# A change to a kernel

A Trainium2 kernel in Tile. Each change is traced through the code before it is run; then its result is given, and at the end why.

## The inputs

From the reference program:

~~~python
D_MODEL = 1024
BATCH = 1
SEQ = 256
DEPTH = 2
CHUNK = 64
Q_BLOCK = 128
MLA_HEADS = 8
Q_LORA = 384
KV_LORA = 256
QK_NOPE = 64
QK_ROPE = 32
V_HEAD = 64
ROPE_THETA = 10000.0
MLSTM_HEADS = 8
MLSTM_HEAD_DIM = 64
MLSTM_W = MLSTM_HEADS * MLSTM_HEAD_DIM
MLSTM_CONV = 4
D_FF = 2816
FFN_CONV = 3
MLA_W = MLA_HEADS * V_HEAD
IN_SIZES = (Q_LORA, KV_LORA, QK_ROPE,
            MLSTM_W, MLSTM_W, MLSTM_W, MLSTM_W,
            MLSTM_HEADS, MLSTM_HEADS,
            D_MODEL, D_MODEL)
IN_COLS = sum(IN_SIZES)
DEPTH_2 = 1
GRID_W = 64
CTX_LEN = 256
HEAD_DIM = D_MODEL // 16
A_HEADS = 4
B_HEADS = 4
C_HEADS = 8
A_WIDTH = A_HEADS * HEAD_DIM
B_WIDTH = B_HEADS * HEAD_DIM
C_WIDTH = C_HEADS * HEAD_DIM
MIX_WIDTH = A_WIDTH + B_WIDTH + C_WIDTH
HGRN_CHUNK = 16
HGRN_F_FLOOR = 1e-20
RWKV_W_RANK = 64
RWKV_A_RANK = 64
RWKV_G_RANK = 128
RWKV_LN_EPS = 64e-5
NA_WIN_ROWS = 8
NA_WIN_COLS = 16
NA_COL_BLOCK = 16
NA_KEY_COLS = NA_COL_BLOCK + NA_WIN_COLS
N_GROUPS = 4
D_EXPERT = 512
def setup_inputs(seed=0):
    out = dict(first_inputs(seed))
    for name, value in second_inputs(seed + 1).items():
        if name != "x":
            out[name + "_2"] = value
    return out
def setup_inputs(seed=0):
    import zlib
    import numpy as np
    out = dict(_drawn_inputs(seed))
    spreads = {}
    factors = {'norm_mix_w': 7.831,
     'q_norm_w': 8.0,
     'kv_norm_w': 8.0,
     'mlstm_conv_b': 23.409,
     'mlstm_head_norm_w': 8.0,
     'norm_ffn_w': 5.479,
     'ffn_conv_b': 5.765,
     'norm1_gain_2': 8.0,
     'norm2_gain_2': 40.008,
     'b_ada_2': 3.024,
     'hgrn_gn_gain_2': 64.0,
     'rwkv_w_up_2': 28.832,
     'rwkv_a0_2': 8.0,
     'rwkv_kk_scale_2': 200.0,
     'rwkv_k_a_2': 8.0,
     'rwkv_ln_gain_2': 200.0,
     'rwkv_ln_bias_2': 200.0,
     'na_q_gain_2': 64.0,
     'na_k_gain_2': 64.0,
     'na_rpb_2': 200.0,
     'b_router_group_2': 64.0,
     'b_router_expert_2': 64.0,
     'ctx_2': 4.313,
     'c_ctx_2': 6.004,
     'rwkv_w0_2': 8.0}
    for name, (base, spread) in spreads.items():
        noise = np.random.default_rng([zlib.crc32(name.encode()), seed]).standard_normal(out[name].shape)
        drawn = base * np.exp(spread * noise) if base else spread * noise
        out[name] = jnp.asarray(drawn.astype(out[name].dtype))
    for name, factor in factors.items():
        out[name] = (out[name] * factor).astype(out[name].dtype)
    return out
~~~

## The kernel

This version passes the check below. Parts that the changes do not touch are left out, as marked.

~~~python
import math
from contextlib import ExitStack, contextmanager, nullcontext
import numpy as np
import concourse.bass as bass
import concourse.tile as tile
from concourse import bass_isa, mybir
from concourse._compat import with_exitstack
F32 = mybir.dt.float32
F32R = mybir.dt.float32r
BF16 = mybir.dt.bfloat16
I32 = mybir.dt.int32
AF = mybir.ActivationFunctionType
OP = mybir.AluOpType
AX = mybir.AxisListType
PSUM = bass.MemoryType.PSUM
P = 128
T = 256
NEG = -1.0e30
PSUM_BUFS = {"d": 2, "a": 3, "y": 2, "f": 1}
RK_FIRST = (0, 4)
CX_RAW, CX_RATE = 4, 0.8
NA_AHEAD, NA_STEP = 2, 2
EW = {"ew0": 3, "ew1": 6, "ew2": 1}
SLOTS = ["ew0"] * 3 + ["hhi", "hlo", "late"] + ["ew1"] * 6 + ["raw"] * 3 + ["parts"] * 3 + ["ctx", "two", "ew2"]
OUT_RATES = (0.4, 1.0, 1.0, 0.5)
CX_AT = 3
HG, MID_FIRST, MID_BUFS, RK_SECOND = "fy", 3, 4, (3, 0)
# ... lines 28 to 36 left out
class Blocks:
    def __init__(self):
        self.flat, self.at, self.n = [], {}, 0
    def add(self, name, *parts):
        a = np.concatenate([np.ascontiguousarray(x) for p in parts for x in p], axis=1)
        assert a.dtype == np.float32
        self.at[name] = (self.n, a.shape[1])
        for c in range(0, a.shape[1], 2048):
            x = a[:, c : c + 2048]
            self.flat.append(x.ravel())
            self.n += x.size
    def array(self):
        return np.concatenate(self.flat)
def _tblk(w, cols=None, n=P):
    w = w if cols is None else w[:, cols]
    K, C = w.shape
    return [w[k * P : k * P + P, c : c + n] for c in range(0, C, n) for k in range(K // P)]
# ... lines 54 to 57 left out
def _ffn_order():
    seq, j = [], 0
    for g, n in enumerate(FFN_GROUPS):
# ... lines 61 to 67 left out
class Vecs:
    def __init__(self):
        self.parts, self.at, self.n = [], {}, 0
    def add(self, name, a):
        a = np.asarray(a, np.float32)
        if a.ndim == 1:
            a = a[:, None]
        if a.shape[0] < P:
            a = np.concatenate([a, np.zeros((P - a.shape[0], a.shape[1]), np.float32)])
        self.at[name] = (self.n, a.shape[1])
        self.parts.append(a)
        self.n += a.shape[1]
    def array(self):
        return np.ascontiguousarray(np.concatenate(self.parts, axis=1))
def _lat_cols():
    o = np.cumsum([0, 384, 256, 32, 512, 512, 512, 512, 8, 8, 1024, 1024])
    r = lambda i: list(range(o[i], o[i + 1]))
    z = lambda n: [-1] * n
# ... lines 86 to 95 stand in the diff
    c = Vecs()
    c.add("ident", np.eye(P))
    blk = np.zeros((P, P))
    blk[:64, :64] = 1
    blk[64:, 64:] = 1
    c.add("blk", blk)
    reset = np.ones((P, T))
    reset[:, ::64] = 0
    c.add("reset", reset)
    a, c = c, Vecs()
    inv = (np.float32(10000.0) ** (-np.arange(16, dtype=np.float32) / np.float32(16))).astype(np.float32)
    c.add("inv", np.tile(inv, 8))
    c.add("sgn", np.tile(np.repeat([-1.0, 1.0], 16), 4))
    rep = np.zeros((P, P))
    for p in range(64, 128):
# ... lines 111 to 122 stand in the diff
def _consts2():
    c = Vecs()
    t = np.arange(P)
    q = np.arange(T)
    invq = (np.float32(10000.0) ** (-np.arange(16, dtype=np.float32) / np.float32(16))).astype(np.float32)
    ang = np.concatenate([(q // 64).astype(np.float32)[:, None] * invq, (q % 64).astype(np.float32)[:, None] * invq], axis=1)
    c.add("nacos", np.tile(np.cos(ang).T, (4, 1)))
    c.add("nasin", np.tile(np.concatenate([-np.sin(ang).T, np.sin(ang).T]), (2, 1)))
    perm = np.zeros((P, P))
    perm[t, t ^ 32] = 1
    c.add("perm", perm)
# ... lines 134 to 138 left out
    c.add("down8", np.tile(8 - np.arange(8.0), (P, 1)))
    c.add("count32", np.tile(1 + np.arange(32.0), (P, 1)))
    e, c = c, Vecs()
    s, u = np.arange(64)[:, None], np.arange(64)[None, :]
# ... lines 143 to 148 left out
        same = s // (2 * b) == u // (2 * b)
# ... lines 150 to 153 left out
    qc, kc = t[:, None] % 64, np.arange(64)[None, :]
    w0 = np.clip(qc - 8, 0, 48)
    c.add("nawin", np.where((kc >= w0) & (kc < w0 + 16), 0.0, NEG))
    return k, r, e, n, c
def prep(inputs):
# ... lines 159 to 167 left out
    r = lambda i: np.arange(o[i], o[i + 1])
    first = np.cumsum((0,) + FFN_GROUPS)
    ffn = np.arange(5632).reshape(2, 22, P).transpose(1, 0, 2).reshape(-1)
    for l in range(2):
        s = str(l)
        win = np.concatenate([f["w_in"][l], np.zeros((1024, 1), np.float32)], axis=1)
        w.add("lat" + s, _by_rows(_tblk(win, np.array(_lat_cols()))))
# ... lines 175 to 187 left out
        v.add("qn" + s, _cols(f["q_norm_w"][l]))
        v.add("kvn" + s, _cols(f["kv_norm_w"][l]))
        v.add("cw" + s, np.concatenate([_cols(f["mlstm_conv_w"][l][j]) for j in range(4)], axis=1))
        v.add("cb" + s, _cols(f["mlstm_conv_b"][l]))
        gb = np.zeros((P, 1), np.float32)
# ... lines 193 to 227 left out
    v.add("nk", np.tile(g["na_k_gain"][0], 2))
    a["wup2"] = np.concatenate([g["rwkv_w_up"][0].reshape(P, 256), g["rwkv_a_up"][0].reshape(P, 256), g["rwkv_g_up"][0]], axis=1)
    rp = np.zeros((8, 15, 127), np.float32)
    rp[:, :, 48:79] = g["na_rpb"][0]
    st = rp.strides
# ... lines 233 to 250 left out
        self.pos, self.raw, self.c, self.b = 0, None, -1, -1
# ... lines 252 to 267 left out
class Net:
    def __init__(self, ctx, tc, A, vat, cat, out, dbg=None):
# ... lines 270 to 275 left out
        self.cp, self.ap, self.wp = pool("cp"), pool("ap"), pool("wp")
        self.pp = pool("pp", space=PSUM)
# ... lines 278 to 280 left out
        self.ones = self.cp.tile([P, P], F32, name="ones")
# ... lines 282 to 298 left out
    def tick(self):
        for e in list(self.bg):
            e[2] += e[1]
            while e[2] >= 1:
                e[2] -= 1
                if next(e[0], self) is self:
                    self.bg.remove(e)
                    break
# ... lines 307 to 309 left out
    def V(self, name, j=0, n=1):
        o, _ = self.vat[name]
        return self.vec[:, o + j : o + j + n]
    def C(self, name):
        g, o, n = self.cat[name]
        return self.kon[g][:, o : o + n]
    def uid(self, s):
        self.n += 1
        return f"{s}_{self.n}"
    def ps(self, tag):
        return self.pp.tile([P, 512], F32, tag=tag, bufs=PSUM_BUFS[tag], name=self.uid(tag))
    def tmp(self, cols, tag, dt=F32, bufs=2, rows=P):
        name = self.uid(tag)
        if cols in self.BUFS and rows == P:
            tag, bufs = f"t{cols}", self.BUFS[cols]
        return self.tp.tile([rows, cols], dt, tag=tag, bufs=bufs, name=name)
# ... lines 326 to 330 left out
        at = self.last.get(what)
        f = []
        with self.tc.issue_after(at) if at is not None and what in self.order else nullcontext():
            yield f
        self.last[what] = f[0].ins
    def load(self, src, pool=None, bufs=3):
        n = src.shape[-1]
        raw = (pool or self.wp).tile([P, 2048], F32, tag="raw", bufs=bufs, name=self.uid("raw"))
# ... lines 339 to 343 left out
        hi = self.wp.tile([P, 1024], F32R, tag="hi", bufs=3, name=self.uid("hi"))
# ... lines 345 to 351 left out
    def split(self, hi, lo, src, eng=None):
        self.nc.scalar.copy(hi, src)
        (eng or self.nc.vector).tensor_tensor(lo, src, hi.bitcast(F32), OP.subtract)
    def pair(self, pool, n, tag, bufs=1):
        return tuple(pool.tile([P, n, T], F32R, tag=tag + s, bufs=bufs, name=self.uid(tag + s)) for s in ("hi", "lo"))
    @staticmethod
    def parts(h, ks):
        return [(h[0][:, k, :], h[1][:, k, :]) for k in ks]
    def mm3(self, out, st, h, first=True, last=True):
# ... lines 361 to 367 left out
    def mm3n(self, outs, st, h, width, shared=True, first=True, last=True):
# ... lines 369 to 377 left out
    def proj(self, st, h, n=2):
        ps = self.ps("d")
        for c in range(n):
            self.mm3(ps[:, c * T : c * T + T], st, h)
        return ps
    def proj_steps(self, st, h, n=2):
        ps = self.ps("d")
# ... lines 385 to 390 left out
        ps = [self.ps("d") for _ in range(2)]
# ... lines 392 to 399 left out
        nc.scalar.activation(th, t, AF.Tanh, scale=0.5)
# ... lines 401 to 403 left out
    def ada(self, src, c, bias, mod, parts, pool=None):
        nc = self.nc
        for s in parts:
            for q in range(4 * s, 4 * s + 4):
                raw = self.load(src[q], pool, 3 if pool is None else CX_RAW)
# ... lines 409 to 415 left out
    def pin(self):
        self.tc.keep_in_program_order(self.nc.scalar.preload_act_table_set("natural_log_exp_and_others"))
    def rstd(self, out, ss, d, eps=None, pin=True):
        nc = self.nc
        if pin:
            self.pin()
        nc.scalar.activation(out, ss, AF.Ln, bias=(eps or self.eps6)[: out.shape[0]], scale=1.0 / d)
        nc.scalar.activation(out, out, AF.Exp, scale=-0.5)
    def two(self, tag=None):
        self.twos += 1
        return self.np.tile([P, 2, T], F32, tag=tag or ("twoa", "twob")[self.twos % 2], bufs=2, name=self.uid("two"))
# ... lines 427 to 442 left out
        ps = self.ps("f")
        self.sumsq(ps[:, :T], x, adds)
        r = self.sp.tile([P, T], F32, tag="rstd", name=self.uid("rstd"))
        self.rstd(r, ps[:, :T], 1024)
        return r
    def scaled(self, x, r, gain, shift):
        nc = self.nc
        hhi, hlo = self.pair(self.ap, 8, "h")
        for k in range(8):
# ... lines 452 to 455 left out
            a = nc.scalar.activation(hhi[:, k, :], t, AF.Identity, bias=shift[:, k : k + 1])
            if k == 0:
                self.normed = a.ins
            b = nc.vector.scalar_tensor_tensor(hlo[:, k, :], t, shift[:, k : k + 1], hhi[:, k, :].bitcast(F32), OP.add, OP.subtract)
        self.normed_v = b.ins
        return self.parts((hhi, hlo), range(8))
    def norm_mod(self, x, norm, scale, shift, adds=True):
        gain = self.np.tile([P, 8], F32, tag="gain", name=self.uid("gain"))
        self.nc.vector.scalar_tensor_tensor(gain, scale, 1.0, norm, OP.add, OP.mult)
        return self.scaled(x, self.rstd_x(x, adds), gain, shift)
    def norms(self, x, norm, scale, shift):
        nc, w = self.nc, self.V("fnw", 0, 8)
        gain, w2 = (self.np.tile([P, 8], F32, tag=t, name=self.uid(t)) for t in ("gain", "gw"))
        nc.vector.scalar_tensor_tensor(gain, scale, 1.0, norm, OP.add, OP.mult)
# ... lines 470 to 474 left out
        ps, pw = self.ps("f"), self.ps("a")
        self.sumsq(ps[:, :T], x, weighted=(pw[:, :T], w2))
        r, r2 = self.sp.tile([P, T], F32, tag="rstd", name=self.uid("rstd")), self.tmp(T, "rstd2")
        self.rstd(r2, pw[:, :T], 1024, eps2)
        self.rstd(r, ps[:, :T], 1024, pin=False)
# ... lines 480 to 483 left out
    def transpose(self, out, in_):
        k = in_.shape[0]
        self.nc.tensor.transpose(out, in_, self.C("ident")[:k, :k])
    def rope_tables(self, pool):
        nc = self.nc
        pi = self.tmp(T, "rpi", I32)
        nc.sync.dma_start(pi, self.A["pos"].to_broadcast([P, T]))
        ang, n, r = (self.tmp(T, "rp" + s) for s in "abc")
        nc.vector.tensor_copy(ang, pi)
        nc.vector.tensor_scalar(ang, ang, self.C("inv"), None, OP.mult)
        magic = 12582912.0
        nc.vector.tensor_scalar(n, ang, 1.0 / (2 * math.pi), magic, OP.mult, OP.add)
        nc.vector.tensor_scalar(n, n, magic, None, OP.subtract)
# ... lines 497 to 504 left out
        self.sin, self.cos, self.cs = (pool.tile([P, T], F32, name="rope" + s) for s in ("sin", "cos", "cs"))
        nc.scalar.activation(self.sin, r, AF.Sin)
        nc.vector.tensor_scalar(self.sin, self.sin, self.C("sgn"), None, OP.mult)
# ... lines 508 to 510 left out
        nc.scalar.activation(self.cos, n, AF.Sin)
        nc.vector.tensor_copy(self.cs[64:96, :], self.cos[64:96, :])
        nc.vector.tensor_copy(self.cs[96:128, :], self.sin[96:128, :])
    def mixer(self, l, mp, x, mod):
        nc = self.nc
        s = str(l)
        mt = lambda shape, name, dt=F32, tag=None: mp.tile([P] + shape, dt, tag=tag or name, name=self.uid(name))
        v2 = lambda ap: ap.rearrange("p (a t) -> p a t", a=2)
        h = self.norm_mod(x, self.V("nmix" + s, 0, 8), mod[:, 8:16], mod[:, 0:8])
        self.tick()
        if l == 0:
# ... lines 522 to 585 stand in the diff
            st = Stream(self, "cv" + s)
            cw = self.tmp(40, "cwh")
            nc.vector.tensor_scalar(cw, self.V("cw" + s, 0, 40), 0.5, None, OP.mult)
            for i in range(4):
                ps = self.proj(st, h)
                for c in range(2):
                    j = 2 * i + c
                    acc = self.tmp(T, "cacc")
                    src = ps[:, c * T : c * T + T]
                    nc.scalar.activation(acc, src, AF.Identity, bias=cw[:, 32 + j : 33 + j], scale=cw[:, 24 + j : 25 + j])
                    for d in (1, 2, 3):
# ... lines 597 to 602 left out
            for c in range(2):
                ps = self.ps("d")
                self.mm3n([ps[:, :T], ps[:, T:]], st, h, T)
                nc.scalar.copy(vm[:, :, c * T : c * T + T], v2(ps))
# ... lines 607 to 610 left out
        nc.scalar.activation(e1, e1, AF.Exp)
        nc.scalar.activation(e1, e1, AF.Ln, bias=self.one[:8])
        nc.vector.tensor_scalar(lf, gf, 0.0, None, OP.min)
        nc.vector.tensor_tensor(lf, lf, e1, OP.subtract)
        b = self.tmp(T, "bcum", bufs=1, rows=8)
        nc.vector.tensor_tensor_scan(b, self.C("reset")[:8], lf, 0.0, OP.mult, OP.add)
        ap = gi
        nc.vector.tensor_tensor(ap, gi, b, OP.subtract)
        cm = self.tmp(T, "cm", bufs=1, rows=8)
        nc.vector.tensor_tensor_scan(cm, self.C("resetn")[:8], ap, 0.0, OP.add, OP.max)
# ... lines 621 to 630 left out
        nc.vector.tensor_tensor(ch(nm), ch(cm), sml[:, 0:4].unsqueeze(2).to_broadcast([8, 4, 64]), OP.max)
        nc.vector.scalar_tensor_tensor(ng, nm, -1.0, b, OP.mult, OP.subtract)
# ... lines 633 to 635 left out
        nc.vector.memset(off, NEG)
# ... lines 637 to 641 left out
        for c in range(4):
            nc.vector.tensor_tensor(ch(rr[:, c * T : c * T + T]), ch(ap), ov[:, c, :].unsqueeze(2).to_broadcast([8, 4, 64]),
                                    OP.add)
        pm = self.ps("a")
        for k in range(2):
            for i in range(2):
                self.transpose(pm[:, (2 * k + i) * 8 : (2 * k + i) * 8 + 8], mrow[:, k * T + i * P : k * T + i * P + P])
        mcol = mt([2, 2, 8], "mcol")
        nc.vector.tensor_copy(mcol, pm[:, :32].rearrange("p (k i h) -> p k i h", k=2, i=2))
        guard = mt([2, 8], "guard")
        nc.scalar.activation(guard, mcol[:, 1], AF.Exp)
        conv = conv()
# ... lines 654 to 685 stand in the diff
            st = Stream(self, "gt" + s)
            for i in range(10):
                dst = sgo[:, 2 * i : 2 * i + 2, :] if i < 2 else sg[:, 2 * i - 4 : 2 * i - 2, :]
                nc.scalar.activation(dst, v2(self.proj(st, h)), AF.Tanh, scale=0.5)
                yield
        gates = gates()
        py = [self.ps("y") for _ in range(2)]
        den = mt([2, 8], "den")
        for hd in range(8):
            b0 = 64 * (hd % 2)
            pe = self.ps("a")
            for c in range(4):
                c0, nk = ((0, P), (P, T))[c // 2]
                nc.tensor.matmul(pe[64 * (c % 2) : 64 * (c % 2) + 64, c0 : c0 + nk], self.C("ident")[0:8, hd : hd + 1].to_broadcast([8, 64]),
                                 rr[:, c * T : c * T + nk], start=c < 2, stop=False, skip_group_check=True)
            for o in (0, 2 * P):
                nc.tensor.matmul(pe[:, o : o + P], self.identb, self.laterb, start=False, stop=True, skip_group_check=True)
            wgt = self.tmp(384, "wgt")
            nc.scalar.activation(wgt[:, :P], pe[:, :P], AF.Exp, bias=mcol[:, 0, 0, hd : hd + 1])
            nc.scalar.activation(wgt[:, P:], pe[:, P : 3 * P], AF.Exp, bias=mcol[:, 0, 1, hd : hd + 1])
            ps = self.ps("a")
            for i, (c0, nk) in enumerate(((0, P), (P, T))):
                nc.tensor.matmul(ps[:, c0 : c0 + nk], qk[b0 : b0 + 64, hd // 2, i * P : i * P + P],
                                 qk[b0 : b0 + 64, 4 + hd // 2, :nk], start=True, stop=True, skip_group_check=True)
            e = self.tmp(384, "esm")
            for i, (c0, nk) in enumerate(((0, P), (P, T))):
                nc.vector.scalar_tensor_tensor(e[:, c0 : c0 + nk], ps[:, c0 : c0 + nk], 0.125, wgt[:, c0 : c0 + nk], OP.mult,
                                               OP.mult, accum_out=den[:, i, hd : hd + 1])
            next(gates, None)
            self.pv(py, e, vm, hd)
            self.tick()
        d2 = self.tmp(16, "den2")
        dv = d2.rearrange("p (a b) -> p a b", a=2)
# ... lines 719 to 725 stand in the diff
        for i, hm in enumerate(hms):
            nc.vector.tensor_tensor(v8(hm), v8(py[i]), d2[:, 8 * i : 8 * i + 8].unsqueeze(2).to_broadcast([P, 8, 64]), OP.mult)
            sq = self.tmp(512, "hsq")
            nc.scalar.activation(sq, hm, AF.Square)
            nc.vector.tensor_reduce(ss[:, 8 * i : 8 * i + 8], v8(sq), AX.X, OP.add)
        for _ in gates:
            pass
        self.rstd(ss, ss, 64)
        for i, hm in enumerate(hms):
            nc.vector.tensor_tensor(v8(hm), v8(hm), ss[:, 8 * i : 8 * i + 8].unsqueeze(2).to_broadcast([P, 8, 64]), OP.mult)
            for j in range(4):
                self.transpose(pt[j // 2][:, (j % 2) * T + i * P : (j % 2) * T + i * P + P], hm[:, j * P : j * P + P])
        hn = self.tmp(4, "hnh")
        nc.vector.tensor_scalar(hn, self.V("hn" + s, 0, 4), 0.5, None, OP.mult)
# ... lines 740 to 749 stand in the diff
            for e in range(2):
                self.mm3(pa[:, e * T : e * T + T], st, yap)
                self.mm3(pb[:, e * T : e * T + T], st, ymp)
            ta, tb = self.tmp(512, "mga"), self.tmp(512, "mgb")
            fl = lambda ap: ap.rearrange("p a t -> p (a t)")
            nc.vector.scalar_tensor_tensor(ta, fl(sg[:, j : j + 2, :]), 1.0, pa, OP.add, OP.mult)
            nc.vector.scalar_tensor_tensor(tb, fl(sg[:, 8 + j : 10 + j, :]), 1.0, pb, OP.add, OP.mult)
            nc.vector.tensor_tensor(ta, ta, tb, OP.add)
            self.split(m[0][:, j : j + 2, :], m[1][:, j : j + 2, :], v2(ta))
            self.tick()
        gh = self.np.tile([P, 8], F32, tag="gh", name=self.uid("gh"))
        nc.vector.tensor_scalar(gh, mod[:, 16:24], 0.5, None, OP.mult)
        st = Stream(self, "wo" + s)
        mp_ = self.parts(m, range(8))
        for i in range(4):
            ps = self.proj(st, mp_)
# ... lines 766 to 768 left out
            self.tick()
    def pv(self, py, e, v, hd):
# ... lines 771 to 776 left out
        c = slice(hd * 64, hd * 64 + 64)
        k = dict(skip_group_check=True)
        nc.tensor.matmul(py[0][:, c], et[:, :P], v[:, 0, c], start=True, stop=True, **k)
        nc.tensor.matmul(py[1][:, c], et[:, P : 2 * P], v[:, 0, c], start=True, stop=False, **k)
        nc.tensor.matmul(py[1][:, c], et[:, 2 * P :], v[:, 1, c], start=False, stop=True, **k)
    def ffn(self, l, fp, x, mod, rk):
        nc = self.nc
        s = str(l)
        h = self.norm_mod(x, self.V("nffn" + s, 0, 8), mod[:, 32:40], mod[:, 24:32])
        if l == 0:
            with self.tc.issue_after(self.normed):
                self.cb2 = self.silu_row(self.A["c_l"])
        st = Stream(self, "ff" + s)
# ... lines 790 to 798 left out
        for op in _ffn_order():
            n += 1
            ps = new.pop(0) if new else self.ps("dy"[n // 2 % 2])
            if op[0] == "u":
# ... lines 803 to 806 left out
                for c in range(2):
# ... lines 808 to 810 left out
                    nc.scalar.activation(acc, src, AF.Identity, bias=self.V("fcb" + s, q), scale=self.V("fcw" + s, 88 + q))
                    for d in (1, 2):
                        nc.vector.scalar_tensor_tensor(acc[:, d:], src[:, : T - d], self.V("fcw" + s, (2 - d) * 44 + q), acc[:, d:],
# ... lines 814 to 818 left out
                hh, hl = (fp.tile([P, T], F32R, tag=n, bufs=9, name=self.uid(n)) for n in ("hidh", "hidl"))
                self.split(hh, hl, g, nc.gpsimd)
# ... lines 821 to 829 left out
            self.tick()
    def norm_heads(self, py, den, hi, lo, heads=slice(0, 8)):
        nc = self.nc
        h0, n = heads.start, heads.stop - heads.start
        vh = lambda ap: ap.rearrange("p (h v) -> p h v", h=n)
        rinv = self.tmp(16, "rinv")[:, : 2 * n].rearrange("p (a b) -> p a b", a=2)
        nc.vector.reciprocal(rinv, den[:, :, heads])
        pt = [self.ps("a") for _ in range(0, n, 4)]
        for i in range(2):
            yn = self.tmp(512, "yn")[:, : 64 * n]
            nc.vector.tensor_tensor(vh(yn), vh(py[i][:, 64 * h0 : 64 * (h0 + n)]), rinv[:, i].unsqueeze(2).to_broadcast([P, n, 64]), OP.mult)
            for j in range(n // 2):
                self.transpose(pt[j // 2][:, (j % 2) * T + i * P : (j % 2) * T + i * P + P], yn[:, j * P : j * P + P])
        for j, ps in enumerate(pt):
            c = slice(2 * j, min(2 * j + 2, n // 2))
            self.split(hi[:, c, :], lo[:, c, :], ps.rearrange("p (a t) -> p a t", a=2)[:, : c.stop - c.start, :])
    def setup(self):
        nc, A = self.nc, self.A
        t = lambda shape, name: self.ap.tile([P] + shape, F32, name=name)
# ... lines 849 to 857 left out
        t = lambda shape, name: lp.tile([P] + shape, F32, name=name)
        self.naK = t([4, T], "naK")
        self.naV = t([2, 512], "naV")
        nc.vector.memset(self.rkS, 0.0)
    def ada_of(self, parts, pool=None):
        A = self.A
        for p in parts:
            l, s = p // 6, (p % 6,)
            if l < 2:
                yield from self.ada(A["ada"][l], self.cb, self.V(f"adab{l}", 0, 48), self.mods[l], s, pool)
            else:
                yield from self.ada(A["ada2"], self.cb2, self.V("adab2", 0, 48), self.mod_l, s, pool)
    def first(self):
        nc, x = self.nc, self.x
# ... lines 872 to 877 stand in the diff
                    self.rope_tables(rp)
                for l in range(2):
                    self.part = 1
                    self.background(self.ada_of(ADA_PARTS[2 * l]), ADA_RATE[2 * l])
                    with self.pool(f"mix{l}") as mp, self.phase(f"m{l}", {256: 6, 384: 5, 512: 5}):
                        self.mixer(l, mp, x, self.mods[l])
                        self.drain()
                    self.dump(f"xmid{l}", x)
                    with self.pool(f"ffn{l}") as fp, self.pool(f"rkc{l}") as kp, self.phase(f"f{l}", {256: 8, 512: 4}):
                        self.consts("rk", kp)
# ... lines 888 to 891 left out
    def hgrn_gates(self, pres, lfs, ks):
        nc = self.nc
        parts = [self.tmp(512, "hga") for _ in pres]
        for f, a in zip(pres, parts):
            nc.scalar.activation(a, f, AF.Abs)
        self.pin()
        for a in parts:
            nc.scalar.activation(a, a, AF.Exp, scale=-1.0)
        for a in parts:
            nc.scalar.activation(a, a, AF.Ln, bias=self.one)
        for f, a, lf, k in zip(pres, parts, lfs, ks):
            nc.vector.scalar_tensor_tensor(lf, f, 0.0, a, OP.min, OP.subtract)
            nc.vector.tensor_tensor(a, lf, f, OP.subtract)
            nc.scalar.activation(k, a, AF.Exp)
            nc.vector.tensor_scalar(lf, lf, math.log(1e-20), None, OP.max)
    def na_norm(self, st, h, gain, out, rope, tag):
        nc = self.nc
        v2 = lambda ap: ap.rearrange("p (a t) -> p a t", a=2)
        sqs, qs, pss = [], [], []
        for _ in out:
            ps = (yield from self.proj_steps(st, h)) if rope else self.proj(st, h)
            sq = self.two("twoa").rearrange("p a t -> p (a t)") if rope else self.tmp(512, "nsq")
            nc.scalar.activation(sq, ps, AF.Square)
            pq = self.ps(tag)
            nc.tensor.matmul(pq, self.C("blk"), sq, start=True, stop=True)
            sqs.append(sq), qs.append(pq), pss.append(ps)
            if len(out) > 1:
                yield
        self.pin()
        for sq, pq in zip(sqs, qs):
            nc.scalar.activation(sq, pq, AF.Ln, bias=self.eps6, scale=1.0 / 64)
        for o, sq, ps in zip(out, sqs, pss):
            nc.scalar.activation(sq, sq, AF.Exp, scale=-0.5)
            if not rope:
                nc.vector.scalar_tensor_tensor(o, v2(ps), gain, v2(sq), OP.mult, OP.mult)
# ... lines 927 to 930 left out
            nc.tensor.matmul(pr, self.C("perm"), t, start=True, stop=True)
            n = o[0].shape[1] // T
            bc = lambda ap: ap.unsqueeze(1).to_broadcast([P, n, T])
            vn = lambda ap: ap.rearrange("p (a t) -> p a t", a=n)
            for i, q in enumerate(o):
                nc.vector.tensor_tensor(vn(q), vn(t[:, i * n * T : (i + 1) * n * T]), bc(self.C("nacos")), OP.mult)
            nc.vector.tensor_tensor(v2(t), v2(pr), self.C("nasin").unsqueeze(1).to_broadcast([P, 2, T]), OP.mult)
            for i, q in enumerate(o):
                nc.vector.tensor_tensor(q, q, t[:, i * n * T : (i + 1) * n * T], OP.add)
    def context(self, cxp, rp):
        nc, A = self.nc, self.A
        v2 = lambda ap: ap.rearrange("p (a t) -> p a t", a=2)
        with self.pool("cx") as cx, self.phase("c", {256: 6, 512: 5}):
# ... lines 944 to 948 left out
            for i, _ in enumerate(self.ada(A["ada2"], cc, self.V("adab2", 0, 48), self.mod_c, (0, 1), cx)):
# ... lines 950 to 996 left out
    def hgrn_ctx(self, cx, h, st):
# ... lines 998 to 1004 left out
        pv = self.ps("a")
# ... lines 1006 to 1020 left out
        ps = self.ps("a")
# ... lines 1022 to 1028 left out
    def rwkv(self, rp, j, m, lat):
        nc = self.nc
        v2 = lambda ap: ap.rearrange("p (a t) -> p a t", a=2)
        ti = lambda shape, tag, bufs=1: rp.tile([P] + shape, F32, tag=tag, bufs=bufs, name=self.uid(tag))
        bc2 = lambda ap: ap.unsqueeze(1).to_broadcast([P, 2, T])
        nk = 2 if lat else 1
        mk, mv = m[f"k{j}"], m[f"v{j}"]
        up = ti([3 * T] if lat else [2 * T], "up")
        nc.scalar.dma_start(up, self.A["wup2"][:, : 3 * T if lat else 2 * T])
        sq = self.tmp(T, "ksq")
        nc.scalar.activation(sq, mk, AF.Square, scale=self.V("kk_scale", j))
        ps = self.ps("a")
# ... lines 1041 to 1043 left out
        nc.scalar.activation(sq, sq, AF.Ln, scale=2.0**16)
        nc.scalar.activation(sq, sq, AF.Exp, scale=-0.5)
# ... lines 1046 to 1057 left out
        kt, at = ti([2, T], "kt"), ti([2, T], "at")
# ... lines 1059 to 1062 left out
        before = lambda d: slice(0, 64) if d == 0 else slice(1, 65)
# ... lines 1064 to 1068 left out
        for d in range(2):
            pa = self.ps("a")
# ... lines 1071 to 1082 left out
        nc.scalar.activation(cum, cum, AF.Exp, scale=-1.0)
# ... lines 1084 to 1094 left out
            kds = self.sp.tile([P, T], F32, tag="rstd", name=self.uid("kds"))
# ... lines 1096 to 1098 left out
        vn = ti([2, P], "vn")
        ps = self.ps("a")
# ... lines 1101 to 1120 left out
        for h2 in range(2):
            hs = slice(64 * h2, 64 * h2 + 64)
            sl = lambda t: t[:, 4 * h2 : 4 * h2 + 4, :].rearrange("p (a s) c -> p a s c", a=2)
            for src, kind in ((kt, 0), (at, 1)):
                ps = self.ps("a")
                for step in range(4):
                    for p in range(2):
                        d, c, r, tok = unit(step, p)
                        nc.tensor.matmul(ps[r, step * w : step * w + w], src[hs, d, tok], kr[hs, d, :, tok], start=True, stop=True,
                                         skip_group_check=True)
                pv = ps[:, : 4 * w].rearrange("p (a s c) -> p a s c", a=2, s=2)
# ... lines 1132 to 1188 left out
        for step in range(4):
# ... lines 1190 to 1198 left out
            if lat:
                pc = self.ps("a")
                for h2 in range(2):
                    hs = slice(64 * h2, 64 * h2 + 64)
                    for p in range(2):
                        d, c, r, tok = unit(step, p)
                        nc.tensor.matmul(pc[hs, p * 64 : p * 64 + 64], S[hs, d, j, :], kr[hs, d, 1, tok], start=True, stop=True,
                                         skip_group_check=True)
# ... lines 1207 to 1240 left out
        ps = self.ps("a")
        nc.tensor.matmul(ps[:, :T], self.C("blk"), y, start=True, stop=True)
        nc.vector.scalar_tensor_tensor(y, ps[:, :T], -1.0 / 64, y, OP.mult, OP.add)
        sq = self.tmp(T, "gsq")
        nc.scalar.activation(sq, y, AF.Square)
        ps = self.ps("a")
# ... lines 1247 to 1253 left out
        ps = self.ps("a")
        nc.tensor.matmul(ps[:, :T], self.C("blk"), b, start=True, stop=True)
        nc.vector.tensor_tensor(b, ps[:, :T], mv, OP.mult)
        ps = self.ps("a")
# ... lines 1258 to 1260 left out
        hi, lo = self.y_pair(2 + j)
# ... lines 1262 to 1264 left out
        st = Stream(self, "rk")
# ... lines 1266 to 1279 left out
        for j, at in enumerate(RK_SECOND):
# ... lines 1281 to 1285 left out
    def hgrn(self, h, m):
        nc = self.nc
        v2 = lambda ap: ap.rearrange("p (a t) -> p a t", a=2)
        a, b, c = (self.ew["ew0"].tile([P, 2048], F32, tag="ew", bufs=EW["ew0"], name=self.uid("hg")) for _ in range(3))
        Q = a.rearrange("p (d j h t) -> p d j h t", d=2, j=2, h=2)
        K, G = (b[:, 1024 * i : 1024 * i + 1024].rearrange("p (d j t) -> p d j t", d=2, j=2) for i in range(2))
# ... lines 1292 to 1295 left out
        st = Stream(self, "hg")
# ... lines 1297 to 1303 left out
        ps = self.proj(st, h)
# ... lines 1305 to 1314 left out
        ps = self.proj(st, h)
        z, th = self.tmp(512, "hz"), self.tmp(512, "hth")
        nc.scalar.activation(th, ps, AF.Tanh, scale=0.5)
# ... lines 1318 to 1323 left out
        V = [t.rearrange("p a (b c) -> p (a b) c", b=2) for t in (self.two("twoa"), v1)]
# ... lines 1325 to 1344 left out
        for lev in range(8):
# ... lines 1346 to 1354 left out
            pv = self.ps(HG[1])
# ... lines 1356 to 1390 left out
            for d in range(2):
                ps = self.ps(HG[1])
                for j in range(2):
                    q = Q[:, d, j, :, (1 - d) * P : (2 - d) * P]
                    nc.tensor.matmul(ps[:, j * T : j * T + T].rearrange("p (h t) -> p h t", h=2), keys[:, d, j], q, start=True, stop=True,
                                     skip_group_check=True)
# ... lines 1397 to 1413 left out
        sq = self.tmp(512, "hsq")
        nc.scalar.activation(v2(sq), od, AF.Square)
        ps = self.ps(HG[1])
# ... lines 1417 to 1424 left out
        q, k = ([self.y_tile(i, s, F32) for i in (4, 6, 7)] for s in ("hi", "lo"))
# ... lines 1426 to 1430 left out
        st = Stream(self, "na")
# ... lines 1432 to 1441 left out
    def neighbourhood(self, np_, m):
        nc = self.nc
        q, kl, vl = m["q"], m["k"], m["vl"]
        py = [self.ps("y") for _ in range(2)]
        den = np_.tile([P, 2, 8], F32, name="naden")
        def scores(hd):
            hs = slice(64 * (hd % 2), 64 * (hd % 2) + 64)
            bias = self.two("twoa").rearrange("p a t -> p (a t)")[:, :384].rearrange("p (x c) -> p x c", c=64)
            nc.sync.dma_start(bias, self.A["rpb"][:, hd * 384 : hd * 384 + 384].rearrange("p (x c) -> p x c", c=64))
            nc.gpsimd.tensor_tensor(bias, bias, self.C("nawin").unsqueeze(1).to_broadcast([P, 6, 64]), OP.add)
            for i in range(2):
                ps = self.ps("d")
                for n, k in enumerate((kl[hd // 2][hs], self.naK[hs, hd // 2, :])):
                    nc.tensor.matmul(ps[:, n * T : n * T + T], q[hd // 2][hs, i * P : i * P + P], k, start=True, stop=True,
                                     skip_group_check=True)
                s = self.tmp(512, "nas")
                b0 = 2 * (1 - i)
# ... lines 1459 to 1461 left out
                mx = self.tmp(1, "namx", bufs=4)
# ... lines 1463 to 1469 left out
        for hd, i in todo:
# ... lines 1471 to 1494 left out
    def y_pair(self, i):
        pair = [self.y_tile(i, s, F32R).rearrange("p (a t) -> p a t", t=T) for s in ("hi", "lo")]
# ... lines 1497 to 1501 left out
        st = Stream(self, name)
# ... lines 1503 to 1510 left out
    def middle(self):
        nc, x = self.nc, self.x
        self.ew = {"ew0": self.ectx.enter_context(self.pool("ew0"))}
        with self.pool("yp") as yp, self.pool("mid") as mp, self.phase("s", {256: 3, 512: MID_BUFS}):
            self.yp, self.Y = yp, {}
            rkl = ExitStack()
            rp = rkl.enter_context(self.pool("rkl", side="right"))
# ... lines 1518 to 1560 left out
        at = self.tmp(2, "foi", bufs=3)
# ... lines 1562 to 1572 left out
        ps = self.ps("a")[:, :36]
# ... lines 1574 to 1583 left out
        ps = self.ps("a")[:, :74].rearrange("p (i c) -> p i c", i=2)
# ... lines 1585 to 1611 left out
    def route(self, mp, lg):
# ... lines 1613 to 1643 left out
        ps = self.ps("a")
        nc.tensor.matmul(ps[:, 0:64], self.C("before"), mask.rearrange("p i e -> p (i e)"), start=True, stop=False, skip_group_check=True)
        nc.tensor.matmul(ps[:, 32:64], self.ones, mask[:, 0, :], start=False, stop=True, skip_group_check=True)
        nc.vector.scalar_tensor_tensor(pos, ps[:, :64].rearrange("p (i e) -> p i e", i=2), 1.0, mask, OP.add, OP.mult)
        ge, gs, e2, p1, p2, ew = t(4, "ge"), c("gs"), c("e2"), c("p1"), c("p2"), t(8, "ew")
# ... lines 1649 to 1662 left out
    def tokens(self, pool, xn, pos, comb, tags):
# ... lines 1664 to 1668 left out
        of = lambda i: sel[:, i].rearrange("p e j -> p (e j)")
        xe = pool.tile([P, 8, P], F32, tag=tags[3], name=self.uid("xe"))
        for q in range(2):
            ps = self.ps("a")
            for k in range(4):
                d = (4 * q + k) * P
                for i in range(2):
                    nc.tensor.matmul(ps[:, k * P : k * P + P], xn[:, i, d : d + P], of(i), start=i == 0, stop=i == 1,
                                     skip_group_check=True)
# ... lines 1678 to 1687 left out
        ps = self.ps("a")
# ... lines 1689 to 1692 left out
        for i in range(2):
            nc.tensor.matmul(ps[:, T : T + 1], sw[:, i * P : i * P + P], self.ones[:, 0:1], start=i == 0, stop=i == 1,
                             skip_group_check=True)
# ... lines 1696 to 1711 left out
            w = [tile(self.wp, 2048, tag="raw", bufs=3)]
        elif kind == "parts":
            w = [tile(self.wp, 1024, tag=t, bufs=3) for t in ("hi", "lo")]
        elif kind == "ctx":
            w = [tile(self.lp, 1024, tag=t) for t in ("naK", "naV")]
# ... lines 1717 to 1729 left out
    def experts(self, tokens, wgu, wdown, g2, following=lambda: None, last=False):
# ... lines 1731 to 1743 left out
        nc.scalar.activation(a, pg, AF.Tanh, scale=0.5)
# ... lines 1745 to 1751 left out
        py = [self.ps("y") for _ in range(2)]
# ... lines 1753 to 1845 left out
~~~

## The check

Each version is built for the chip and then run in the instruction-level simulator with its race detector on. The run must end, and the outputs must be finite and agree with the reference within bounds. A version can fail by a data race, a semaphore race, a deadlock, NaN or inf, wrong values, a read of memory that it has not written, or a refusal by the build. The simulator fills memory that was never written with NaN and refuses most reads of bytes that still belong to an earlier tile. Tile gives a tile its slot at its first write; tiles of one tag take their slots in the order in which the code first writes them, while other ready work may be reordered; a deadlock over slots is found when the kernel is built. The race detector takes semaphore waits and drains, with what follows from them, as order. Queue order serves between TensorE's matmuls and transposes, except in the row-tile case below; on another engine it does not order a compute instruction's write after an earlier compute instruction's read, whatever the distance. It also counts as data races, when nothing orders them, two engines on one PSUM bank and 32-partition quadrant, reads included; two matmuls from different row tiles of one tiling mode into one bank and quadrant; and two Pool instructions in which different Q7 cores both read or both write the same 16 partitions, the cores being counted from each operand's start partition. A wait on an engine's compute instruction covers its earlier compute instructions. Most reads of SBUF or PSUM bytes last written under another tensor's name are refused, padding included.

## Change 1, to the kernel above

~~~diff
--- before.py
+++ after.py
@@ -86,10 +86,8 @@
     kr = r(2)
     return r(0) + r(7) + z(24) + r(8) + z(24) + kr + kr[16:] + kr[:16] + r(1)
 def _uq_cols():
-    nope = [h * 96 + i for h in range(8) for i in range(64)]
-    rope = [h * 96 + 64 + i for h in range(8) for i in range(32)]
-    swap = [h * 96 + 64 + (i + 16) % 32 for h in range(8) for i in range(32)]
-    return nope + rope + swap
+    head = list(range(96)) + [64 + (i + 16) % 32 for i in range(32)]
+    return [h * 96 + i for h in range(8) for i in head]
 def _ukv_cols():
     return [h * 128 + i for h in range(8) for i in range(64)] + [h * 128 + 64 + i for h in range(8) for i in range(64)]
 def _consts():
@@ -111,12 +109,7 @@
         rep[p, p % 32 :: 32] = 1
     c.add("rep", rep)
     c.add("resetn", np.where(reset > 0, 0.0, NEG))
-    mq = np.zeros((P, P))
-    mq[::32, :64] = 1
-    c.add("mq", mq)
-    mk = np.zeros((P, 64))
-    mk[::32] = NEG
-    c.add("mk", mk)
+    c.add("mk", np.where(np.arange(P)[:, None] < 64, NEG, np.zeros((P, 64))))
     t = np.arange(P)
     c.add("later", np.where(t[None, :] > t[:, None], NEG, 0.0))
     return a, c
@@ -522,64 +515,65 @@
             with self.tc.issue_after(self.normed_v):
                 nc.vector.tensor_copy(self.identb, self.C("ident"))
                 nc.vector.tensor_copy(self.laterb, self.C("later"))
+                nc.vector.tensor_copy(self.maskb, self.C("mk"))
         st = Stream(self, "lat" + s)
-        lat = mp.tile([P, 16, T], F32R, tag="lat", name=self.uid("lat"))
-        cq, ckv = (lat[:, 0:3, :], lat[:, 3:6, :]), (lat[:, 6:8, :], lat[:, 8:10, :])
-        sskv = self.ps("f")
-        ssq = sskv[:, T : T + 4]
+        lat = mt([16, T], "lat", F32R)
+        cq, ckv = (tuple(lat[:, o + i * n : o + i * n + n, :] for i in (0, 1)) for o, n in ((0, 3), (6, 2)))
+        raw = mt([8, T], "raw", F32, "kf")
         sqk = mt([8, T], "sqk", F32, "qk")
-        def latent(dst, j, ps, w, sq):
-            nc.scalar.activation(sq, ps, AF.Square)
-            nc.scalar.activation(dst[0][:, j, :], ps, AF.Identity, scale=w)
-            nc.vector.scalar_tensor_tensor(dst[1][:, j, :], ps, w, dst[0][:, j, :].bitcast(F32), OP.mult, OP.subtract)
+        pn = self.ps("f")
+        bcn = lambda ap, n: ap.unsqueeze(1).to_broadcast([ap.shape[0], n, T])
+        def latent(j, ps, w):
+            nc.scalar.activation(sqk[:, j, :], ps, AF.Square)
+            nc.scalar.activation(raw[:, j, :], ps, AF.Identity, scale=w)
+        def normed(dst, j, n, d):
+            for i in range(1, n):
+                nc.vector.tensor_tensor(sqk[:, j, :], sqk[:, j, :], sqk[:, j + i, :], OP.add)
+            o = pn[:, (j > 0) * T : (j > 0) * T + T]
+            nc.tensor.matmul(o, self.ones, sqk[:, j, :], start=True, stop=True, skip_group_check=True)
+            r = self.tmp(T, "rlat")
+            self.rstd(r, o, d)
+            x = raw[:, j : j + n, :]
+            nc.vector.tensor_tensor(x, x, bcn(r, n), OP.mult)
+            self.split(*dst, x)
         p0, p1 = self.proj4(st, h)
-        latent(cq, 0, p0[:, :T], self.V("qn" + s, 0), sqk[:, 0, :])
-        latent(cq, 1, p0[:, T:], self.V("qn" + s, 1), sqk[:, 1, :])
+        latent(0, p0[:, :T], self.V("qn" + s, 0))
+        latent(1, p0[:, T:], self.V("qn" + s, 1))
+        latent(2, p1[:, :T], self.V("qn" + s, 2))
         self.tick()
         gi, gf = self.tmp(T, "gi", bufs=1, rows=8), self.tmp(T, "gf", bufs=1, rows=8)
         nc.vector.tensor_scalar(gi, p1[0:8, T:], self.V("gb" + s)[0:8], None, OP.add)
         nc.vector.tensor_scalar(gf, p1[32:40, T:], self.V("gb" + s)[32:40], None, OP.add)
         krm = mt([T], "krm")
         nc.vector.tensor_tensor(krm[64:128, :], p1[64:128, T:], self.cs[64:128, :], OP.mult)
-        latent(cq, 2, p1[:, :T], self.V("qn" + s, 2), sqk[:, 2, :])
         self.tick()
+        normed(cq, 0, 3, 384)
         p2 = self.proj(st, h)
         for j in range(2):
-            latent(ckv, j, p2[:, j * T : j * T + T], self.V("kvn" + s, j), sqk[:, 3 + j, :])
+            latent(3 + j, p2[:, j * T : j * T + T], self.V("kvn" + s, j))
         self.tick()
+        normed(ckv, 3, 2, 256)
+        qf, kf, vn = mt([8, T], "qf"), mt([8, T], "kf"), mt([2, 512], "vn")
         pk = self.ps("a")
         nc.tensor.matmul(pk[:, :T], self.C("rep")[64:128, :], krm[64:128, :], start=True, stop=True)
-        krope = mt([T], "krope")
-        nc.scalar.copy(krope, pk[:, :T])
-        qn, qr, kn, vn = mt([4, T], "qn"), mt([2, T], "qr"), mt([4, T], "kn"), mt([2, 512], "vn")
         cqp, ckvp = self.parts(cq, range(3)), self.parts(ckv, range(2))
         st = Stream(self, "uq" + s)
+        for b in range(4):
+            pq = v2(self.proj(st, cqp))
+            nc.scalar.copy(qf[0:64, 2 * b : 2 * b + 2, :], pq[0:64])
+            nc.vector.tensor_tensor(qf[64:128, 2 * b : 2 * b + 2, :], pq[64:128], bcn(self.cs[64:128, :], 2), OP.mult)
+            if b == 1:
+                nc.scalar.copy(kf[64:128], bcn(pk[64:128, :T], 8))
+            if b % 2:
+                self.tick()
         for b in range(2):
-            nc.scalar.copy(qn[:, 2 * b : 2 * b + 2, :], self.proj(st, cqp))
-        for i in range(2):
-            for j in range(5):
-                nc.tensor.matmul(ssq[:, 2 * (j // 3) + i : 2 * (j // 3) + i + 1], sqk[:, j, i * P : i * P + P],
-                                 self.ones[:, 0:1], start=j in (0, 3), stop=j in (2, 4), skip_group_check=True)
-        for j in range(2):
-            nc.tensor.matmul(sskv[:, :T], self.ones, sqk[:, 3 + j, :], start=j == 0, stop=j == 1)
-        rq, rkc, rkv = self.tmp(2, "rq"), self.tmp(2, "rkc"), mt([T], "rkv")
-        self.rstd(rq, ssq[:, 0:2], 384)
-        self.rstd(rkc, ssq[:, 2:4], 256, pin=False)
-        self.rstd(rkv, sskv[:, :T], 256, pin=False)
-        nc.vector.tensor_scalar(rq, rq, (64 + 32) ** -0.5, None, OP.mult)
-        pa, pb = self.proj(st, cqp), self.proj(st, cqp)
-        qt = self.tmp(512, "qt")
-        bc2 = lambda ap: ap.unsqueeze(1).to_broadcast([P, 2, T])
-        nc.vector.tensor_tensor(qr, v2(pa), bc2(self.cos), OP.mult)
-        nc.vector.tensor_tensor(v2(qt), v2(pb), bc2(self.sin), OP.mult)
-        nc.vector.tensor_tensor(qr, qr, v2(qt), OP.add)
-        self.tick()
-        for b in range(2):
-            nc.vector.tensor_tensor(kn[:, 2 * b : 2 * b + 2, :], v2(self.proj(st, ckvp)), bc2(rkv), OP.mult)
+            pq = v2(self.proj(st, ckvp))
+            nc.scalar.copy(kf[0:64, 4 * b : 4 * b + 4 : 2, :], pq[0:64])
+            nc.vector.tensor_copy(kf[0:64, 4 * b + 1 : 4 * b + 4 : 2, :], pq[64:128])
         pv = [self.ps("d") for _ in range(2)]
         self.mm3n(pv, st, ckvp, 512, False)
         for i in range(2):
-            nc.scalar.activation(vn[:, i, :], pv[i], AF.Identity, scale=rkc[:, i : i + 1])
+            nc.scalar.copy(vn[:, i, :], pv[i])
         self.tick()
         qk, vm = mt([8, T], "qk"), mt([2, 512], "vm")
         def conv():
@@ -654,32 +648,26 @@
         py = [self.ps("y") for _ in range(2)]
         msum = mt([2, 8], "msum")
         for hd in range(8):
-            b0, r0 = 64 * (hd % 2), 32 * (hd % 4)
             ps = self.ps("a")
             for i, (c0, nk) in enumerate(((0, P), (P, T))):
-                t = slice(i * P, i * P + P)
                 o = ps[:, c0 : c0 + nk]
-                nc.tensor.matmul(o, qn[b0 : b0 + 64, hd // 2, t], kn[b0 : b0 + 64, hd // 2, :nk], start=True, stop=False,
-                                 skip_group_check=True)
-                nc.tensor.matmul(o, qr[r0 : r0 + 32, hd // 4, t], krope[r0 : r0 + 32, :nk], start=False, stop=False,
-                                 skip_group_check=True)
-                nc.tensor.matmul(o[:, nk - 64 :], self.C("mq")[r0 : r0 + 1, :], self.C("mk")[r0 : r0 + 1, :], start=False, stop=True,
-                                 skip_group_check=True)
+                nc.tensor.matmul(o, qf[:, hd, i * P : i * P + P], kf[:, hd, :nk], start=True, stop=False, skip_group_check=True)
+                nc.tensor.matmul(o[:, nk - 64 :], self.identb, self.maskb, start=False, stop=True, skip_group_check=True)
             mx = self.tmp(2, "mx", bufs=4)
             nc.vector.tensor_reduce(mx[:, 0:1], ps[:, 0:P], AX.X, OP.max)
             nc.vector.tensor_reduce(mx[:, 1:2], ps[:, P : 3 * P], AX.X, OP.max)
-            nc.vector.scalar_tensor_tensor(mx, mx, -1.0, rq, OP.mult, OP.mult)
+            nc.vector.tensor_scalar(mx, mx, -((64 + 32) ** -0.5), None, OP.mult)
             e = self.tmp(384, "esm")
-            nc.scalar.activation(e[:, :P], ps[:, :P], AF.Exp, bias=mx[:, 0:1], scale=rq[:, 0:1], accum_out=msum[:, 0, hd : hd + 1])
-            nc.scalar.activation(e[:, P:], ps[:, P : 3 * P], AF.Exp, bias=mx[:, 1:2], scale=rq[:, 1:2],
-                                 accum_out=msum[:, 1, hd : hd + 1])
+            for i, c in enumerate((slice(0, P), slice(P, 3 * P))):
+                nc.scalar.activation(e[:, c], ps[:, c], AF.Exp, bias=mx[:, i : i + 1], scale=(64 + 32) ** -0.5,
+                                     accum_out=msum[:, i, hd : hd + 1])
             next(conv, None)
             self.pv(py, e, vn, hd)
             self.tick()
         for _ in conv:
             pass
-        ya = self.pair(mp, 4, "ya")
-        self.norm_heads(py, msum, *ya)
+        ya = mt([2, 4, T], "ya", F32R, "kf")
+        self.norm_heads(py, msum, ya[:, 0], ya[:, 1])
         sgo = mt([4, T], "sgo", F32, "vn")
         sg = mp.tile([P, 16, T], F32, tag="lat", name=self.uid("sg"))
         def gates():
@@ -719,7 +707,7 @@
         nc.vector.scalar_tensor_tensor(dv, den, -1.0, den, OP.mult, OP.max)
         nc.vector.tensor_tensor(dv, dv, guard, OP.max)
         nc.vector.reciprocal(d2, d2)
-        ym = (mt([4, T], "ymh", F32R, "qn"), mt([4, T], "yml", F32R, "kn"))
+        ym = mt([2, 4, T], "ym", F32R, "qf")
         pt = [self.ps("a") for _ in range(2)]
         v8 = lambda ap: ap.rearrange("p (h v) -> p h v", h=8)
         hms, ss = [self.tmp(512, "yn") for _ in range(2)], self.tmp(16, "hss")
@@ -740,10 +728,10 @@
         for j in range(4):
             t = self.tmp(T, "hmt")
             nc.vector.scalar_tensor_tensor(t, sgo[:, j, :], 1.0, pt[j // 2][:, (j % 2) * T : (j % 2) * T + T], OP.add, OP.mult)
-            nc.scalar.activation(ym[0][:, j, :], t, AF.Identity, scale=hn[:, j : j + 1])
-            nc.vector.scalar_tensor_tensor(ym[1][:, j, :], t, hn[:, j : j + 1], ym[0][:, j, :].bitcast(F32), OP.mult, OP.subtract)
+            nc.scalar.activation(ym[:, 0, j], t, AF.Identity, scale=hn[:, j : j + 1])
+            nc.vector.scalar_tensor_tensor(ym[:, 1, j], t, hn[:, j : j + 1], ym[:, 0, j].bitcast(F32), OP.mult, OP.subtract)
         m = self.pair(self.ap, 8, "h")
-        yap, ymp = self.parts(ya, range(4)), self.parts(ym, range(4))
+        yap, ymp = (self.parts((a[:, 0], a[:, 1]), range(4)) for a in (ya, ym))
         st = Stream(self, "br" + s)
         for j in range(0, 8, 2):
             pa, pb = self.ps("d"), self.ps("d")
@@ -872,6 +860,7 @@
         with self.pool("cxm") as cxp, self.pool("cb") as self.cbp:
             with self.pool("rope") as rp:
                 self.identb, self.laterb = (rp.tile([P, P], BF16, name=n) for n in ("identb", "laterb"))
+                self.maskb = rp.tile([P, 64], BF16, name="maskb")
                 m = self.context(cxp, rp)
                 self.part = 1
                 with self.phase("r", {}):
~~~

### Trace

1. The diff, hunk by hunk.
 - `_uq_cols`: 1024 columns, reordered per head as 64 nope, 32 rope, 32 swapped rope.
 - `_consts`: `mq` goes; `mk` becomes [128, 64], NEG in rows 0 to 63 and 0 below.
 - Mixer, latents: `maskb` is copied at l == 0. `lat` is the same 16 KiB tile. `raw` [8, T] takes tag "kf" and `sqk` keeps tag "qk". `pn` takes the "f" bank, and `normed` normalizes before the split.
 - Mixer, q/k/v: `qf`, `kf` [8, T] replace `qn`, `qr`, `kn`, `krope`, `rkv`, `rq`, `rkc`.
 - Heads: one K=128 matmul plus a bf16 mask matmul; the softmax scale is constant.
 - `ya` takes tag "kf", `ym` tag "qf"; each is one [2, 4, T] tile.
 - `first`: `maskb` [P, 64] BF16 in pool "rope".

2. Do weight columns meet the new reads? `head` is 0..95 followed by 64+(i+16)%32, so 128 per head and 8·128 = 1024, as 512+256+256 before. `proj` makes two 128-column blocks; b = 0 gives heads 0 and 1, b = 3 heads 6 and 7. Four projections were used before (two, `pa`, `pb`) and four are used now, so the ukv blocks in the same stream start at the same place. Closed.

3. Latents. `latent(0..2)` write `sqk[:, 0:3]` and `raw[:, 0:3]`; `latent(3 + j)` writes 3 and 4. `normed(cq, 0, 3, 384)` adds 1 and 2 into 0 and puts the sum over partitions in `pn[:, 0:256]`. `normed(ckv, 3, 2, 256)` adds 4 into 3 and uses `pn[:, 256:512]`, since `(j > 0) * T` is 256. The squares are of the unweighted `ps`, so the divisor and order match an RMS norm. `raw` holds ps·w and is multiplied by r once. The index generator gives 0:3, 3:6, then 6:8, 8:10, so no overlap in `lat`. Columns 5 to 7 of `raw` and `sqk` are unwritten, and no printed line reads them.

4. Does the second `start=True` in `pn` hurt the first half? The Trainium skill's PSUM page says that only bits of the bank are cleared, not data, and the first group is a single finished matmul. Its other warning is a bank collision: ScalarE reads `o` in `rstd` while TensorE may write the other half. Both are accesses of one tile and one bank, and Tile serializes same-bank pairs of two engines. Closed.

5. "f" has one slot. `pn` is now live from `normed(cq...)` to the Ln of `normed(ckv...)`, with a `self.tick()` between; previously no tick stood between the first write and last read of `sskv`. Could the ticked work ask for "f"? The background at this point is `self.ada_of(...)`; the body of `ada` is partly left out. Its visible line loads `raw` into SBUF and no "f" request is printed. `self.cb2 = self.silu_row(...)` suggests a row operand but does not settle it. This remains an unseen line, not a found fault. The earlier `rstd_x` bank is read by its own `rstd` before the latents begin.

6. "d" slots: `p0, p1` occupy both. `p0` is read by latents 0 and 1; `p1` by latent 2, `gi`, `gf` and `krm`. All are written before `p2 = self.proj`. `p2` is fully read by `latent(3 + j, ...)`. `pk` is an "a" tile read at b == 1, and no tick precedes that read after its write. No slot cycle is visible.

7. Tag "kf": `raw`, `kf`, `ya`, in that first-write order, each 8·256·4 = 8 KiB. The last read of `raw` is the split in `normed(ckv...)`; the first write of `kf` is at b == 1, later. `kf` is last read by hd = 7's score matmul; `ya` is first written in `norm_heads`, after the loop. Tag "qf": `qf` ends at hd = 7, `ym` begins after the second head loop. Tag "qk": `sqk` ends in `normed(ckv...)`, before `conv` is created. None of the three waits on a later user of its own tile.

8. Is `qf` complete? For each b, ScalarE fills `qf[0:64, 2b:2b+2]` and VectorE `qf[64:128, 2b:2b+2]`; b = 0, 1, 2, 3 covers heads 0 to 7. Both read one PSUM tile, in different quadrants as well as under Tile's ordering. The VectorE multiply has one PSUM input and `cs` at start partition 64, so it has neither two PSUM inputs nor two SBUF inputs in different quadrants.

9. Is `kf` complete? `kf[64:128]` takes all 8 heads through a step-0 source of 8·256 = 2048 elements; the ScalarE page allows 4K from PSUM. For the nope rows, kv block j has head 2j in partitions 0:64 and 2j+1 in 64:128. With b = 0, the lower half goes to slots 0, 2 (`0:4:2`) and the upper to 1, 3 (`1:4:2`). With b = 1 they are 4, 6 and 5, 7; 5:8 stays in bounds. The upper copy moves partitions 64:128 to 0:64: is a changed start legal? `nc.vector.tensor_scalar(gf, p1[32:40, T:], ...)` already moves 32 to 0 on VectorE, and 64 rows starting at 64 stay within the memory. Its input is a single PSUM tensor.

10. Rope algebra. `rep[p, p % 32 :: 32] = 1` for p of 64..127 makes `pk[m]` = krm[64 + m%32] + krm[96 + m%32], the rotated key in every 32 rows. So `kf[64:96]` and `kf[96:128]` both hold it. `qf[64:96]` is q·cos and `qf[96:128]` is swapped q·sin, with the sign inside `sin`. The K=128 product gives nope plus (q cos + swap sin)·k, which is the previous value.

11. Mask. `identb` as stationary passes `maskb` through: query rows 0 to 63 of each block get NEG on the last 64 keys. For i = 0 these are keys 64:128, for i = 1 keys 192:256, as the old outer product gave. Mixed fp32 and bf16 accumulation into one group also stands in `pe` with `identb` and `laterb`. The second `start=True` at 128:384 clears bits only after block 0's matmuls were issued, and matmuls complete in program order. These operands span all 128 rows, so the old 32-row tiles into one bank disappear. `maskb` is written at l == 0 before any head, and pool "rope" encloses both layers. NEG fits bf16's range.

12. Softmax. mx = -max·96^-0.5 and `scale` is the same constant; r is already in q. `vn` is copied unscaled because `ckv` is normalized. Removed `rq`, `rkc`, `rkv` have no printed reader left; neither do `mq`, `bc2` or `krope` in the mixer.

13. `ya[:, 0]` is [P, 4, T], so `hi[:, c, :]` and `parts` index as before; `ym[:, 0, j]` is [P, T]. Both halves are written for j = 0..3 before the "br" matmuls.

14. Space in the mixer: 16 KiB is added (`qf`, `kf`) and 20 KiB removed (`krope` 1, `qn` 4, `qr` 2, `kn` 4, `rkv` 1, `ya` 8). `maskb` adds 128 bytes against 512 removed with `mq`. `rlat` is a shared "t256" tile used at once, so it adds no slot.

15. No fault found. The riskiest new access is the single "f" bank held across a tick, open only by the unseen body of `ada`. The next is the reuse of tag "kf", closed by the split of `raw` standing before the copy at b == 1. The mathematics and the writers of every new operand agree, so the change is expected to pass.

Verdict before the run: it passes the check (chance of passing: 85 in 100).

### Result

The version passed the check. It also gave the right result on a Trainium2 chip.

## Why change 1 passed

A near version deadlocked:

~~~text
DeadlockException: Deadlock detected!
Tile ew_2408_15731 (needed by I-15733, InstDMACopy from kernel.py::1711) is waiting for a slot of tag 'naK' of pool 'left' (bufs=1); all of that tag's slots are held by naK_87.
Tile ew_2409_15732 (needed by I-15734, InstDMACopy from kernel.py::1711) is waiting for a slot of tag 'naV' of pool 'left' (bufs=1); all of that tag's slots are held by naV_88.
Tile ya_304_2107 (needed by I-2125, InstTensorTensor from kernel.py::347) is waiting for a slot of tag 'kf' of pool 'mix0' (bufs=1); all of that tag's slots are held by ya_303_2106.
[cut]
~~~

From that version to this one (the hunks that bear on the fault; 4 others are left out):

~~~diff
--- before.py
+++ after.py
@@ -666,6 +667,6 @@
         for _ in conv:
             pass
-        ya = tuple(mt([8, T], "ya", F32R, "kf")[:, 4 * i : 4 * i + 4, :] for i in (0, 1))
-        self.norm_heads(py, msum, *ya)
+        ya = mt([2, 4, T], "ya", F32R, "kf")
+        self.norm_heads(py, msum, ya[:, 0], ya[:, 1])
         sgo = mt([4, T], "sgo", F32, "vn")
         sg = mp.tile([P, 16, T], F32, tag="lat", name=self.uid("sg"))
@@ -707,5 +708,5 @@
         nc.vector.tensor_tensor(dv, dv, guard, OP.max)
         nc.vector.reciprocal(d2, d2)
-        ym = tuple(mt([8, T], "ym", F32R, "qf")[:, 4 * i : 4 * i + 4, :] for i in (0, 1))
+        ym = mt([2, 4, T], "ym", F32R, "qf")
         pt = [self.ps("a") for _ in range(2)]
         v8 = lambda ap: ap.rearrange("p (h v) -> p h v", h=8)
~~~

The easiest place to break was the one-slot tag "kf", which `raw`, `kf` and `ya` share in turn. The version holds because `ya = mt([2, 4, T], "ya", F32R, "kf")` is one tile whose halves are slices, and because `raw` is last read by the split in `normed(ckv, 3, 2, 256)` before `kf` is first written, while `kf` is last read by the score matmul of hd = 7 before `norm_heads` writes `ya`.

The near version built `ya` with `tuple(mt([8, T], "ya", F32R, "kf")[...] for i in (0, 1))`: two `mt` calls, two whole tiles. The message names them: `ya_304_2107` waits for the slot of 'kf' (bufs=1) held by `ya_303_2106`. The waiting instruction is an InstTensorTensor, which fits the subtract that writes `lo` in `split`. The subtract reads `hi` while it first writes `lo`, so the first cannot be released before the second is written. The deciding rule, slots per tag with bufs=1, comes from the message. The 'naK' and 'naV' waits in it are likely knock-on.

`ym` had the same form on tag "qf" and would likely have stuck too; not run alone. That build produced no program. This version also gave the right result on the chip.

The trace in hindsight. Step 7 decided it, with step 13: one tile per tag at a time, ordered by last read and first write, and `ya[:, 0]`, `ya[:, 1]` as slices of a single tile. Step 14 recounts: 16 KiB added, 1 + 4 + 2 + 4 + 1 + 8 = 20 KiB removed. Step 5 rested on the left-out body of `ada`; the pass shows that the ticked work did not deadlock with `pn` on the one "f" slot. Step 15 ranked that unseen doubt above the "kf" reuse, which was the place where the near version stuck.

To carry over. When a change moves a hi/lo pair onto a tag with one slot, count the tile calls, not the slices: two tiles cannot share it when the instruction that first writes one reads the other, as the subtract in `split` does, whereas two slices of one tile can.
